# A change to a kernel

A Trainium2 kernel in raw Bass. Each change is traced through the code before it is run; then its result is given, and at the end why.

## The inputs

From the reference program:

~~~python
D_MODEL = 1024
BATCH = 1
SEQ = 256
DEPTH = 2
N_MIXERS = 2
N_NSA_LAYERS = (DEPTH + 1) // 2
N_HG_LAYERS = DEPTH // 2
EPS = 1e-6
ROPE_THETA = 10000.0
NSA_HEADS = 16
NSA_KV_GROUPS = 4
NSA_HPG = NSA_HEADS // NSA_KV_GROUPS
NSA_HEAD_DIM = D_MODEL // NSA_HEADS
NSA_Q_W = NSA_HEADS * NSA_HEAD_DIM
NSA_KV_W = NSA_KV_GROUPS * NSA_HEAD_DIM
NSA_IN = 2 * NSA_Q_W + 6 * NSA_KV_W + 3 * NSA_HEADS
CMP_BLOCK = 32
CMP_STRIDE = 16
CMP_HIDDEN = 4 * NSA_HEAD_DIM
SEL_BLOCK = 64
SEL_TOPK = 16
WINDOW = 512
NSA_QBLOCK = 128
HG_EXPAND = 128
HG_HEADS = D_MODEL // HG_EXPAND
HG_KDIM = HG_EXPAND
HG_VDIM = D_MODEL // HG_HEADS
HG_K_W = HG_HEADS * HG_KDIM
HG_V_W = HG_HEADS * HG_VDIM
HG_IN = 2 * HG_K_W + 2 * HG_V_W
HG_CHUNK = 64
kernel_name = "nsa_hgrn2_interleaved_hybrid"
_drawn_inputs = setup_inputs
def setup_inputs(seed: int = 0) -> dict:
    key = jax.random.key(seed)
    ks = jax.random.split(key, 16)
    nrm = lambda k, shape: jax.random.normal(k, shape, jnp.float32)
    w = lambda k, shape, fan_in: nrm(k, shape) * fan_in ** -0.5
    hd = NSA_HEAD_DIM
    return {
        "x": nrm(ks[0], (BATCH, SEQ, D_MODEL)),
        "norm_w": 1.0 + 0.01 * nrm(ks[1], (DEPTH, D_MODEL)),
        "nsa_w_in": w(ks[2], (N_NSA_LAYERS, D_MODEL, NSA_IN), D_MODEL),
        "nsa_pe_k": 0.02 * nrm(ks[3], (N_NSA_LAYERS, CMP_BLOCK, hd)),
        "nsa_pe_v": 0.02 * nrm(ks[4], (N_NSA_LAYERS, CMP_BLOCK, hd)),
        "nsa_wk1": w(ks[5], (N_NSA_LAYERS, CMP_BLOCK * hd, CMP_HIDDEN), CMP_BLOCK * hd),
        "nsa_wk2": w(ks[6], (N_NSA_LAYERS, CMP_HIDDEN, hd), CMP_HIDDEN),
        "nsa_wv1": w(ks[7], (N_NSA_LAYERS, CMP_BLOCK * hd, CMP_HIDDEN), CMP_BLOCK * hd),
        "nsa_wv2": w(ks[8], (N_NSA_LAYERS, CMP_HIDDEN, hd), CMP_HIDDEN),
        "nsa_w_out": w(ks[9], (N_NSA_LAYERS, NSA_Q_W, D_MODEL), NSA_Q_W),
        "hg_w_in": w(ks[10], (N_HG_LAYERS, D_MODEL, HG_IN), D_MODEL),
        "hg_lb_logits": 0.5 * nrm(ks[11], (DEPTH, HG_K_W)),
        "hg_norm": 1.0 + 0.01 * nrm(ks[12], (N_HG_LAYERS, HG_V_W)),
        "hg_w_out": w(ks[13], (N_HG_LAYERS, HG_V_W, D_MODEL), HG_V_W),
        "final_norm": 1.0 + 0.01 * nrm(ks[14], (D_MODEL,)),
    }
def setup_inputs(seed=0):
    import zlib
    import numpy as np
    out = dict(_drawn_inputs(seed))
    spreads = {}
    factors = {'norm_w': 6.819,
     'nsa_pe_k': 8.0,
     'nsa_pe_v': 32.893,
     'hg_norm': 60.462,
     'final_norm': 33.144}
    for name, (base, spread) in spreads.items():
        noise = np.random.default_rng([zlib.crc32(name.encode()), seed]).standard_normal(out[name].shape)
        drawn = base * np.exp(spread * noise) if base else spread * noise
        out[name] = __import__('jax').numpy.asarray(drawn.astype(out[name].dtype))
    for name, factor in factors.items():
        out[name] = (out[name] * factor).astype(out[name].dtype)
    return out
~~~

## The kernel

This version passes the check below. Parts that the changes do not touch are left out, as marked.

~~~python
from contextlib import ExitStack
import numpy as np
import concourse.bass as bass
from concourse import mybir
P = 128
D = 1024
S = 256
KT = D // P
TT = S // P
UW = 512
H, G, R, HD = 16, 4, 4, 64
CB, CS, NC, NP_ = 32, 16, 15, 32
CH = 256
HH = 8
EPS = 1e-6
NEG = -1e30
NQ = 4
LEVELS = [1, 2, 4, 8, 16, 32, 64]
F32 = mybir.dt.float32
FR = mybir.dt.float32r
BF16 = mybir.dt.bfloat16
U8 = mybir.dt.uint8
ALU = mybir.AluOpType
ACT = mybir.ActivationFunctionType
AX = mybir.AxisListType
NSA_Q, NSA_KC, NSA_KS, NSA_KW, NSA_GL, NSA_Z = 0, 1024, 1536, 2048, 2560, 2608
UNITS = [("nsa", NSA_KC), ("nsa", NSA_KS), ("nsa", NSA_KW), ("nsa", NSA_Q), ("nsa", NSA_Q + UW),
         ("nsa", NSA_Z), ("nsa", NSA_Z + UW), ("nsa_out", 0), ("nsa_out", UW),
         ("hg", 2048), ("hg", 2560), ("hg", 1024), ("hg", 0), ("hg", 1536), ("hg", 512),
         ("hg", 3072), ("hg", 3584), ("hg_out", 0), ("hg_out", UW)]
U_KC, U_KS, U_KW, U_Q0, U_Q1, U_Z0, U_Z1, U_O0, U_O1 = range(9)
V_V0, V_V1, V_F0, V_Q0, V_F1, V_Q1, V_Z0, V_Z1, V_O0, V_O1 = range(9, 19)
NRAW = 2
NS = 3
ITEMS = [(0, gp, 2 * gp + g2, rp, None) for gp in range(2) for g2 in range(2) for rp in range(2)]
ITEMS += [(1, gp, 2 * gp + g2, rp, b) for gp in range(2) for g2 in range(2) for rp in range(2)
          for b in range(2)]
NI = len(ITEMS)
JOBS = [(i, gp) for i in range(2) for gp in range(2)]
ITEM_JOB = [JOBS.index((it[0], it[1])) for it in ITEMS]
JOB_LAST = [max(n for n in range(NI) if ITEM_JOB[n] == j) for j in range(4)]
JOB_FIRST = [min(n for n in range(NI) if ITEM_JOB[n] == j) for j in range(4)]
Z_ORDER = [(V_Z0, 0), (V_Z1, 0), (V_Z0, 1), (V_Z1, 1)]
STEPS_L = ["diag"] + LEVELS
BEFORE = (4, 4, 2, 0, 1, 1, 0, 1, 3)
ACT_TURNS = ()
AMONG = (10, 11, 22)
def schedule():
    out = []
    def add(*step, banks=()):
        out.append((step, tuple(banks)))
    def pa(u, t, bank, slices=range(4)):
        for sl in slices:
            add("pa", u, t, sl, banks=(bank,))
    def pb(u, m2, bank, slices=range(4)):
        for sl in slices:
            add("pb", u, m2, sl, banks=(bank,))
    def stage(j):
        for half in range(2):
            add("stage", j, half, banks=(4 + half,))
    for t in range(TT):
        for q in range(2):
            add("hT", 0, t, q, banks=(4 + 2 * t + q,))
    pb(U_KC, 0, 0)
    pb(U_KC, 1, 1)
    pa(U_KS, 0, 2)
    pa(U_KS, 1, 3)
    stage(0)
    add("cmp1", 0, banks=(6,))
    pa(U_KW, 0, 0)
# ... lines 71 to 90 left out
    def filler(n):
        for _ in range(n):
            if fill:
                step, bank = fill.pop(0)
                add(*step, banks=(bank,))
# ... lines 96 to 159 left out
    for step, bank in zs:
# ... lines 161 to 173 left out
def bank_key(step):
    if step[0] in ("pa", "pb"):
        return step[:3]
    if step[0] == "pv":
        return ("pv", ITEM_JOB[step[1]])
    return step
SCHEDULE = schedule()
# ... lines 181 to 183 left out
    for n, (step, banks) in enumerate(SCHEDULE):
# ... lines 185 to 194 left out
USES, LAST = bank_uses()
UNIT_FIRST, UNIT_LAST = {}, {}
for _n, (_step, _) in enumerate(SCHEDULE):
# ... lines 198 to 200 left out
def split_places():
    places, before = ({}, {}), 0
    for u in range(2, len(UNITS)):
        free, used = UNIT_LAST[u - 2], UNIT_FIRST[u]
        for q in range(NQ):
            before = n = max(before, min(used - 1, free + SPREAD.get(u, SPREAD[0])[q]))
            assert n < used
            places[0].setdefault(n, []).append((u, q))
            places[1].setdefault(min(used - 1, n + LAG), []).append((u, q))
    return places
SPREAD = {0: (1, 3, 5, 7), 2: (8, 8, 9, 10), 7: (10, 18, 28, 38), 8: (30, 38, 46, 54), 18: (3, 4, 6, 7), 16: (1, 3, 7, 10), 10: (3, 5, 7, 9)}
GATED_LAG = 2
LAG = 1
SPLIT_HI_AT, SPLIT_LO_AT = split_places()
def program(nc, t_in, out):
    with ExitStack() as ctx:
        def sb(name, shape, dt=F32, scope=ctx):
            return scope.enter_context(nc.sbuf_tensor(name, shape, dt))
# ... lines 219 to 225 left out
        ident = sb("ident", [P, P])
        ident_r = sb("ident_r", [P, P], FR)
        ident_b = sb("ident_b", [P, P], BF16)
        tri_b = sb("tri_b", [P, P], BF16)
        rope = sb("rope", [P, 4, TT, HD])
        rope_c = sb("rope_c", [P, 2, HD])
        c_mask = sb("c_mask", [P, TT, NP_])
        c_valid = sb("c_valid", [P, TT])
        l_mask = sb("l_mask", [P, len(LEVELS), P], U8)
        pe_t = sb("pe_t", [P, 2, CS])
        w2 = sb("w2", [P, 2, 2, HD])
        lbl = sb("lbl", [P, 2, HH])
        lb = sb("lb", [P, 6, HH])
# ... lines 239 to 246 left out
        nsa = ExitStack()
# ... lines 248 to 250 left out
        q2 = sb("q2", [P, H, S], FR, nsa)
        k2 = sb("k2", [P, 2, 2, G, S], FR, nsa)
        v_tok = sb("v_tok", [P, TT, 2, G, HD], F32, nsa)
        l_land = v_tok[:].rearrange("p t b g d -> p (t b g d)")[:, 0:len(LEVELS) * P]
        kc_pad = sb("kc_pad", [P, 2, G, P], FR, nsa)
        vc_bd = sb("vc_bd", [P, 2, P], F32, nsa)
        zT = sb("zT", [P, KT, S], F32, nsa)
        xn = zT[:].rearrange("p k s -> p (k s)").rearrange("p (t d) -> p t d", t=TT)
# ... lines 259 to 261 left out
        rp = sb("rp", [P, 3, UW], F32, pre)
# ... lines 263 to 265 left out
        tri = kcr[:, 0:2].rearrange("p a d -> p (a d)")
        kcs = sb("kcs", [P, 2, P], FR, pre)
        wg = sb("wg", [P, KT, 48], F32, pre)
        wg_hi = sb("wg_hi", [P, KT, 48], FR, pre)
        wg_lo = sb("wg_lo", [P, KT, 48], FR, pre)
# ... lines 271 to 286 left out
        fg = sb("fg", [P, HH, S], F32, hg)
        ft = sb("ft", [P, HH, S], F32, hg)
        attn = sb("attn", [P, TT, HH, P], F32, hg)
        attx = sb("attx", [P, HH, P], F32, hg)
        v_hg = sb("v_hg", [P, TT, D], F32, hg)
        z_hg = sb("z_hg", [P, TT, D], F32, hg)
        y_hg = sb("y_hg", [P, TT, D], F32, hg)
        junk = sb("junk", [P, D], BF16, hg)
        hg.close()
        bank = [ctx.enter_context(nc.psum_tensor(f"bank{b}", [P, 512], F32)) for b in range(8)]
        def sem(name):
            return ctx.enter_context(nc.semaphore(name))
        raw_in = [sem(f"raw_in{i}") for i in range(NRAW)]
        first_in = [sem(f"first_in{q}") for q in range(NQ)]
        w1_in = [sem(f"w1_in{kv}") for kv in range(2)]
        x_in = [sem(f"x_in{t}") for t in range(TT)]
        const_in = sem("const_in")
        wg_in = sem("wg_in")
        g_in = [sem(f"g_in{i}") for i in range(4)]
        hi_done = sem("hi_done")
        lo_done = sem("lo_done")
        ident_in = sem("ident_in")
# ... lines 309 to 314 left out
        idents = sem("idents")
        eps_set = sem("eps_set")
        sumsq = sem("sumsq")
        root = sem("root")
        x_g = sem("x_g")
        rstd = sem("rstd")
        normed = sem("normed")
        r_ab = sem("r_ab")
# ... lines 323 to 328 left out
        wg_hi_d = sem("wg_hi_d")
        wg_lo_d = sem("wg_lo_d")
# ... lines 331 to 341 left out
        lb_v = sem("lb_v")
# ... lines 343 to 357 left out
        def wait_full(eng, key):
            b, k = USES[key]
            eng.wait_ge(filled[b], k + 1)
        def wait_taken(eng, key):
            b, k = USES[key]
            eng.wait_ge(drained[b], k + 1)
        def full(key):
            return filled[USES[key][0]]
        def taken(key):
            return drained[USES[key][0]]
        def bk(key):
            return bank[USES[key][0]]
        def wait_residual(eng, u, t):
            wait_taken(eng, ("pa", u, t))
            wait_taken(eng, ("pa", u + 1, t))
        def wait_unit_used(eng, u):
            wait_full(eng, bank_key(SCHEDULE[UNIT_LAST[u]][0]))
        def wait_pv(eng, it):
            if it == JOB_LAST[ITEM_JOB[it]]:
                wait_full(eng, ("pv", ITEM_JOB[it]))
            else:
                eng.wait_ge(pv_done, it + 1 - sum(j < it for j in JOB_LAST))
        def bc(ap, n, at):
            shape = list(ap.shape)
            return ap.unsqueeze(at).broadcast_to(shape[:at] + [n] + shape[at:])
        def level_totals(s, hh):
            hs = slice(4 * hh, 4 * hh + 4)
            if s == 1:
                return fg[:, hs]
            at = S - 2 * S // s
            return ft[:, hs, at:at + S // s]
        def skipped(lv):
            return LEVELS[lv - 1] if lv and LEVELS[lv - 1] >= 16 else 0
        def totals(s, hh):
            return level_totals(s, hh).rearrange("p h (b u) -> p h b u", u=2)
        def scale_item(pool, it):
            pool.wait_ge(scale_d, it + 1)
            nb = 4 if ITEMS[it][0] == 0 else 2
            v = lambda ap: ap.rearrange("p (a b) -> p a b", a=nb)
            pb_ = prob[:, it % (NS + 1)]
            nc.gpsimd.tensor_tensor(v(pb_), v(pb_), bc(scl[:, it, 0:nb], 512 // nb, 2),
                                    ALU.mult).then_inc(scaled, 1)
        def split_parts(u, q):
            if u not in (U_Z0, U_Z1):
                sl = slice(2 * q, 2 * q + 2)
                return [(w_hi[:, u % 2, sl], raw[:, u % NRAW, sl], w_lo[:, u % 2, sl])]
            tile = lambda w, kk: w[:, u % 2, kk].rearrange("p (r g d) -> p r g d", r=R, d=HD)
            return [(tile(w_hi, kk), raw[:, u % NRAW, kk].rearrange("p (g r d) -> p r g d", r=R, d=HD), tile(w_lo, kk))
                    for kk in (2 * q, 2 * q + 1)]
        CONST_LOADS = [(rope[:], t_in["c_rope"]), (rope_c[:], t_in["c_rope_c"]), (c_mask[:], t_in["c_mask"]),
                       (c_valid[:], t_in["c_valid"]), (tri, t_in["c_tri"]), (l_land, t_in["c_levels"].rearrange("p l q -> p (l q)")),
                       (pe_t[:], t_in["pe"]), (lbl[:], t_in["lb"]),
                       (w2[:, 0], t_in["w2k"].rearrange("(c p) d -> p c d", p=P)),
                       (w2[:, 1], t_in["w2v"].rearrange("(c p) d -> p c d", p=P))]
        N_CONST = len(CONST_LOADS)
        STAGE = [(U_KS, 0), (U_KS, 1), (U_KW, 0), (U_KW, 1), (U_Q0, 0), (U_Q0, 1), (U_Q1, 0), (U_Q1, 1)]
        block = ctx.enter_context(nc.Block())
        def load_w1(eng, kv):
            w = t_in["w1" + kv].rearrange("(a j d) h -> a d j h", a=2, d=HD)
            for a in range(2):
                eng.dma_start(w1[a * HD:(a + 1) * HD], w[a]).then_inc(w1_in["kv".index(kv)], 16)
        @block.sync
        def _(sp):
            sp.dma_start(x[:, 0], t_in["x"][0:P, :]).then_inc(x_in[0], 16)
            sp.dma_start(ident[:], t_in["ident"]).then_inc(ident_in, 16)
            for u, (kind, col) in enumerate(UNITS):
                if u == NRAW:
                    sp.dma_start(wg[:], t_in["nsa"][:, NSA_GL:NSA_Z].rearrange("(k p) n -> p k n", p=P)).then_inc(wg_in, 16)
                    for dst, src in CONST_LOADS:
                        sp.dma_start(dst, src).then_inc(const_in, 16)
                    load_w1(sp, "k")
                if u >= NRAW:
                    sp.wait_ge(lo_done, NQ * (u - NRAW + 1))
                dst = raw[:, u % NRAW]
                w = t_in[kind][:, col:col + UW]
# ... lines 433 to 451 left out
        def raw_count(u):
            return 16 * sum(4 if UNITS[m][0] == "nsa_out" else 2 for m in range(u % NRAW, u + 1, NRAW) if m)
        @block.tensor
        def _(pe):
            def mm(o, lhsT, rhs, start, stop):
                return nc.tensor.matmul(o, lhsT, rhs, start=start, stop=stop, skip_group_check=True)
            def parts(u, sl_first, kk):
                pe.wait_ge(lo_done, NQ * u + kk // 2 + 1)
            def act_ready(L, t, u):
                if u in (U_O0, U_O1):
                    pe.wait_ge(y_lo, 2 * t + 2)
                elif u in (V_O0, V_O1):
                    for q in range(2):
                        wait_taken(pe, ("yT", t, q))
                else:
                    for q in range(2):
                        wait_taken(pe, ("hT", L, t, q))
            for n, (step, banks) in enumerate(SCHEDULE):
                kind = step[0]
                key = bank_key(step)
                b, k = USES[key]
                ps = bank[b]
                first = not any(bank_key(s) == key for s, _ in SCHEDULE[:n])
                last_of_bank = LAST[key] == n
                if first and k > 0:
                    pe.wait_ge(drained[b], k)
                if kind == "hT":
                    _, L, t, q = step
                    pe.wait_ge(normed, TT * L + t + 1)
                    if n == 0:
                        pe.wait_ge(ident_in, 16)
                    src = xn[:, t] if L == 0 else xn_1 if t == 0 else y_hg[:, t]
                    for j in range(4):
# ... lines 485 to 648 left out
        HI_KEYS = [step for step, _ in SCHEDULE if step[0] in ("hT", "yT")]
        def squares(act, norm, t):
            unused = stg[:, 0].rearrange("p c q -> p (c q)") if norm == 0 else xn_1 if (norm, t) == (1, 0) else junk[:]
            nc.scalar.activation(unused, x[:, t], ACT.Square, accum_out=stat[:, norm, 0, t:t + 1]).then_inc(sumsq, 1)
            act.wait_ge(sumsq, TT * norm + t + 1)
            act.wait_ge(eps_set, 1)
            nc.scalar.activation(stat[:, norm, 1, t:t + 1], stat[:, norm, 0, t:t + 1], ACT.Sqrt,
                                 scale=1.0 / D, bias=eps_t[:]).then_inc(root, 1)
        @block.scalar
        def _(act):
            def split_hi(u, quarters=range(NQ)):
                if u >= 2:
                    wait_unit_used(act, u - 2)
                if u:
                    act.wait_ge(raw_in[u % NRAW], raw_count(u))
                for q in quarters:
                    if u == 0:
                        act.wait_ge(first_in[q], 16)
                    for dst, src, _ in split_parts(u, q):
                        m = nc.scalar.activation(dst, src, ACT.Copy)
                    m.then_inc(hi_done, 1)
            act.dma_start(x[:, 1], t_in["x"][P:2 * P, :]).then_inc(x_in[1], 16)
            act.wait_ge(eps_set, 1)
            nc.scalar.activation(rsum[:, 0, 0:1], eps_t[:], ACT.Sqrt).then_inc(act_step, 1)
# ... lines 673 to 676 left out
                squares(act, 0, t)
            for n, (step, _) in enumerate(SCHEDULE):
                kind, key = step[0], bank_key(step)
                if LAST[key] == n:
                    ps = bk(key)
                    if kind == "hT" or kind == "yT":
                        t, q = (step[2], step[3]) if kind == "hT" else (step[1], step[2])
                        wait_full(act, key)
                        nc.scalar.activation(h_hi[:, 4 * q:4 * q + 4, t * P:(t + 1) * P],
                                             ps[:].rearrange("p (k s) -> p k s", k=4), ACT.Copy).then_inc(taken_hi, 1)
                        if step == ("hT", 0, 0, 1):
                            split_hi(0, [0])
                        if step == ("hT", 0, 1, 1):
                            split_hi(0, range(1, NQ))
                            act.wait_ge(ident_in, 16)
                            nc.scalar.activation(ident_r[:], ident[:], ACT.Copy).then_inc(idents, 1)
                            nc.scalar.activation(ident_b[:], ident[:], ACT.Copy).then_inc(idents, 1)
                            split_hi(1)
                            act.wait_ge(wg_in, 16)
                            nc.scalar.activation(wg_hi[:], wg[:], ACT.Copy).then_inc(wg_hi_d, 1)
                            act.wait_ge(const_in, 16 * N_CONST)
                            nc.scalar.activation(tri_b[:], tri, ACT.Copy).then_inc(idents, 1)
                            nc.scalar.activation(l_mask[:].rearrange("p l q -> p (l q)"), l_land, ACT.Copy).then_inc(idents, 1)
                    elif kind == "pa" and step[1] in (U_KS, U_KW, U_Q0, U_Q1):
                        j = STAGE.index(step[1:3])
                        if j >= 2:
                            wait_full(act, ("stage", j - 2, 1))
                        act.wait_ge(r_sum, j + 1)
                        if step[1] in (U_KS, U_KW):
                            nc.scalar.activation(stg[:, j % 2, 0:4].rearrange("p g (u d) -> p g u d", u=2),
                                                 bc(rp[:, 2, 0:G * HD].rearrange("p (g d) -> p g d", d=HD), 2, 2), ACT.Copy).then_inc(r_hi, 1)
                        else:
                            nc.scalar.activation(stg[:, j % 2, :, 0:HD], rp[:, 2].rearrange("p (h d) -> p h d", d=HD), ACT.Copy).then_inc(r_hi, 1)
                    elif kind == "stage":
                        _, j, half = step
                        u, t = STAGE[j]
                        wait_full(act, key)
                        if u in (U_KS, U_KW):
                            dst = k2[:, half, (U_KS, U_KW).index(u), :, t * P:(t + 1) * P]
                        else:
                            h0 = 8 * (u - U_Q0) + 4 * half
                            dst = q2[:, h0:h0 + 4, t * P:(t + 1) * P]
                        nc.scalar.activation(dst, ps[:].rearrange("p (k s) -> p k s", k=4), ACT.Copy).then_inc(taken(key), 1)
                    elif kind == "cmp1":
                        if step[1]:
# ... lines 722 to 811 left out
                    elif kind == "pv":
                        i, gp = JOBS[key[1]]
                        half = (slice(None), slice(4 * gp, 4 * gp + 4), slice(i * P, (i + 1) * P))
                        wait_taken(act, key)
                        nc.scalar.activation(h_hi[half], oT[half], ACT.Copy).then_inc(y_hi, 1)
                    if key == ("pa", U_O1, 0):
                        wait_residual(act, U_O0, 0)
                        squares(act, 1, 0)
                        act.wait_ge(y_lo, 4)
                    if key == ("pa", U_O1, 1):
                        act.wait_ge(root, TT + 1)
                        wait_residual(act, U_O0, 1)
                        squares(act, 1, 1)
                    if kind == "pa" and step[1] == V_O0:
                        t = step[2]
                        wait_taken(act, key)
                        st = lambda k: stat[:, 2, k, t:t + 1]
                        nc.scalar.activation(junk[:, 0:UW], x[:, t, 0:UW], ACT.Square, accum_out=st(3)).then_inc(act_step, 1)
                        act.wait_ge(act_step, 2 + 2 * t)
                        nc.scalar.activation(st(4), st(3), ACT.Identity, scale=1.0 / D, bias=eps_t[:]).then_inc(act_step, 1)
# ... lines 832 to 841 left out
        def _(dve):
            steps = [0]
            def step_(ins):
                ins.then_inc(vec_step, 1)
                steps[0] += 1
            def settled():
                dve.wait_ge(vec_step, steps[0])
            V = nc.vector
            def split_lo(u, quarters=range(NQ)):
                for q in quarters:
                    dve.wait_ge(hi_done, NQ * u + q + 1)
                    for hi, src, lo in split_parts(u, q):
                        m = V.tensor_tensor(lo, src, hi.bitcast(F32), ALU.subtract)
                    m.then_inc(lo_done, 1)
            def gated_lo(job):
                i, gp = JOBS[job]
                half = (slice(None), slice(4 * gp, 4 * gp + 4), slice(i * P, (i + 1) * P))
                dve.wait_ge(y_hi, job + 1)
                V.tensor_tensor(h_lo[half], oT[half], h_hi[half].bitcast(F32), ALU.subtract).then_inc(y_lo, 1)
            def norm(nrm, t, dst, g_n, sig):
                dve.wait_ge(root, TT * nrm + t + 1)
                V.reciprocal(stat[:, nrm, 2, t:t + 1], stat[:, nrm, 1, t:t + 1]).then_inc(rstd, 1)
                dve.wait_ge(rstd, TT * nrm + t + 1)
                dve.wait_ge(g_in[g_n], 16)
                V.scalar_tensor_tensor(dst, x[:, t], stat[:, nrm, 2, t:t + 1], g_row[:], ALU.mult, ALU.mult).then_inc(sig, 1)
# ... lines 867 to 877 left out
                else:
                    V.tensor_tensor(scl[:, it, 0:2], rrec[:, it, 0:2], gv[:, :, 1 + br], ALU.mult).then_inc(scale_d, 1)
            V.memset(eps_t[:], EPS).then_inc(eps_set, 1)
            for t in range(TT):
                norm(0, t, xn[:, t], 0, normed)
            for n, (step, _) in enumerate(SCHEDULE):
                kind, key = step[0], bank_key(step)
                if LAST[key] == n:
                    ps = bk(key)
                    if kind == "hT" or kind == "yT":
                        t, q = (step[2], step[3]) if kind == "hT" else (step[1], step[2])
                        dve.wait_ge(taken_hi, HI_KEYS.index(step) + 1)
                        hs = (slice(None), slice(4 * q, 4 * q + 4), slice(t * P, (t + 1) * P))
                        V.tensor_tensor(h_lo[hs], ps[:].rearrange("p (k s) -> p k s", k=4), h_hi[hs].bitcast(F32),
                                        ALU.subtract).then_inc(taken(key), 1)
                        if step == ("hT", 0, 1, 1):
                            V.memset(flat[HD:P, :, :, :, NC:CS], 0.0).then_inc(flat_zero, 1)
                            dve.wait_ge(lo_done, 1)
                            split_lo(0, range(1, NQ))
                            split_lo(1)
                            dve.wait_ge(wg_hi_d, 1)
                            V.tensor_tensor(wg_lo[:], wg[:], wg_hi[:].bitcast(F32), ALU.subtract).then_inc(wg_lo_d, 1)
                            dve.wait_ge(const_in, 16 * N_CONST)
                            step_(V.tensor_tensor(lb[:, 0], lbl[:, 0], lbl[:, 1], ALU.max))
                            settled()
                            V.tensor_tensor(lb[:, 1:3], lbl[:], bc(lb[:, 0], 2, 1), ALU.subtract).then_inc(lb_v, 1)
                    elif kind == "pa" and step[1] in (U_KS, U_KW, U_Q0, U_Q1):
                        u, t = step[1], step[2]
                        j = STAGE.index((u, t))
                        is_k = u in (U_KS, U_KW)
                        nh = G if is_k else 8
                        if j == 0:
                            dve.wait_ge(const_in, 16 * N_CONST)
                        else:
                            dve.wait_ge(r_sum, j)
                        wait_full(dve, key)
# ... lines 914 to 919 left out
                        V.tensor_tensor(b_[:, :, 0:hf], xin[:, :, hf:HD], bc(si[:, 0:hf], nh, 1), ALU.mult)
                        if is_k:
                            V.tensor_tensor(b_[:, :, hf:HD], xin[:, :, 0:hf], bc(si[:, hf:HD], nh, 1), ALU.mult).then_inc(r_ab, 1)
                            dve.wait_ge(idents, 4)
                            V.tensor_copy(v_tok[:, t, (U_KS, U_KW).index(u)].rearrange("p g d -> p (g d)"), ps[:, G * HD:UW]).then_inc(taken(key), 1)
                        else:
                            V.tensor_tensor(b_[:, :, hf:HD], xin[:, :, 0:hf], bc(si[:, hf:HD], nh, 1), ALU.mult).then_inc(taken(key), 1)
                    elif key[0:2] == ("pb", U_KC):
                        kv = step[2]
# ... lines 929 to 1034 left out
                    elif kind == "pb" and step[1] in (V_F0, V_F1) and step[2] == 1:
                        hh = int(step[1] == V_F1)
                        for m2 in range(2):
                            wait_taken(dve, ("pb", step[1], m2))
                        for h in range(4 * hh, 4 * hh + 4):
                            m = V.tensor_scalar(fg[:, h], fg[:, h], lb[:, 5, h:h + 1], lb[:, 4, h:h + 1], ALU.mult, ALU.add)
# ... lines 1041 to 1043 left out
                    elif kind == "lev":
                        _, lv, hh, c = step
                        dst = attn[:, c, 4 * hh:4 * hh + 4]
                        src = ps[:].rearrange("p (h t) -> p h t", h=4)
                        wait_full(dve, key)
                        if lv == 0:
                            V.tensor_tensor(dst, src, bc(ident[:], 4, 1), ALU.mult).then_inc(taken(key), 1)
                        else:
                            s = LEVELS[lv - 1]
                            keys = slice(0, P - skipped(lv))
                            cut = lambda ap: ap.rearrange("p h (b u s) -> p h b u s", u=2, s=s)[:, :, :, 1]
                            dve.wait_ge(idents, 4)
                            V.copy_predicated(cut(dst[keys]), cut(bc(l_mask[:, lv - 1], 4, 1)[keys]), cut(src[keys])).then_inc(taken(key), 1)
                        if c == 1:
                            hs = slice(4 * hh, 4 * hh + 4)
# ... lines 1059 to 1099 left out
        def _(pool):
            GP = nc.gpsimd
            row = lambda ap: ap.unsqueeze(0).broadcast_to([P, D])
            pool.dma_start(g_row[:], row(t_in["norm_w"][0])).then_inc(g_in[0], 16)
            pool.wait_ge(hi_done, 1)
            for hi, src, lo in split_parts(0, 0):
                m = GP.tensor_tensor(lo, src, hi.bitcast(F32), ALU.subtract)
            m.then_inc(lo_done, 1)
            GP.memset(hidT[:], 0.0).then_inc(zeros, 1)
            GP.memset(kc_pad[:].bitcast(F32), 0.0).then_inc(zeros, 1)
            GP.memset(vc_bd[:], 0.0).then_inc(zeros, 1)
            pool.wait_ge(normed, TT)
            pool.dma_start(g_row[:], row(t_in["norm_w"][1])).then_inc(g_in[2], 16)
            for n, (step, _) in enumerate(SCHEDULE):
                kind, key = step[0], bank_key(step)
                if LAST[key] == n:
                    if kind == "pa" and step[1] in (U_KS, U_KW, U_Q0, U_Q1):
                        u, t = step[1], step[2]
                        j = STAGE.index((u, t))
                        is_k = u in (U_KS, U_KW)
                        w = (G if is_k else 8) * HD
                        if is_k:
                            pool.wait_ge(r_ab, j + 1)
                        else:
                            wait_taken(pool, key)
                        if j:
                            pool.wait_ge(r_lo, j)
                        GP.tensor_tensor(rp[:, 2, 0:w], rp[:, 0, 0:w], rp[:, 1, 0:w], ALU.add).then_inc(r_sum, 1)
                        pool.wait_ge(r_hi, j + 1)
# ... lines 1129 to 1150 left out
                    elif kind == "lev" and step[1] >= 1 and step[3] == 1:
# ... lines 1152 to 1160 left out
                        half = kb[:, 4 * hh:4 * hh + 4].rearrange("p h (b u s) -> p h b u s", u=2, s=s)[:, :, :, 0]
                        GP.tensor_tensor(half, half, bc(totals(s, hh)[:, :, :, 1], s, 3), ALU.mult).then_inc(kb_up, 1)
                    elif kind == "pa" and step[1] in (V_Z0, V_Z1):
                        u, t = step[1], step[2]
                        wait_taken(pool, key)
                        pool.wait_ge(g_in[1], 16)
                        zs = z_hg[:, t, (u - V_Z0) * UW:(u - V_Z0 + 1) * UW]
                        GP.tensor_tensor(zs, zs, g_row[:, (u - V_Z0) * UW:(u - V_Z0 + 1) * UW], ALU.mult).then_inc(z_g, 1)
                        if u == V_Z1 and t == 1:
                            pool.wait_ge(z_g, 4)
                            pool.dma_start(g_row[:], row(t_in["final_norm"])).then_inc(g_in[3], 16)
                    if key == ("hT", 1, 1, 1):
                        pool.wait_ge(normed, 2 * TT)
                        pool.dma_start(g_row[:], row(t_in["hg_norm"])).then_inc(g_in[1], 16)
def shape_constants():
    f = np.float32
    half = HD // 2
    inv = (f(10000.0) ** (-np.arange(half, dtype=f) / f(half))).astype(f)
    def table(pos, scale):
        ang = pos.astype(f)[:, None] * inv[None, :]
        co, si = np.cos(ang), np.sin(ang)
        return np.concatenate([co, co], 1) * f(scale), np.concatenate([-si, si], 1) * f(scale)
    pos = np.arange(S)
    q, k = table(pos, HD ** -0.5), table(pos, 1.0)
    rope = np.stack([q[0], q[1], k[0], k[1]]).astype(f)
    rope = rope.reshape(4, TT, P, HD).transpose(2, 0, 1, 3)
    end = np.arange(NP_) * CS + CB - 1
    c = table(end, 1.0)
    rope_c = np.tile(np.stack(c, 1), (G, 1, 1)).astype(f)
    seen = (end[None, :] <= pos[:, None]) & (np.arange(NP_) < NC)[None, :]
    c_mask = np.where(seen, 0.0, NEG).astype(f).reshape(TT, P, NP_).transpose(1, 0, 2)
    c_valid = seen.any(1).astype(f).reshape(TT, P).T
    a = np.arange(P)
    tri = np.where(a[None, :] <= a[:, None], 0.0, NEG).astype(f)
    lm = np.stack([(a[:, None] // (2 * s) == a[None, :] // (2 * s)) & (a[:, None] // s % 2 == 0) & (a[None, :] // s % 2 == 1)
                   for s in LEVELS], 1).astype(f)
    return {"c_ident": np.eye(P, dtype=f), "c_rope": rope, "c_rope_c": rope_c, "c_mask": c_mask, "c_valid": c_valid,
            "c_tri": tri, "c_levels": lm}
def kernel(x, norm_w, nsa_w_in, nsa_pe_k, nsa_pe_v, nsa_wk1, nsa_wk2, nsa_wv1, nsa_wv2, nsa_w_out,
# ... lines 1200 to 1215 left out
    t_in = {k[3:]: nc.dram_tensor(k, v.shape, mybir.dt.from_np(v.dtype), kind="ExternalInput").ap() for k, v in arrays.items()}
    t_in["ident"] = t_in["c_ident"]
    out = nc.dram_tensor("out", (S, D), F32, kind="ExternalOutput").ap()
# ... lines 1219 to 1222 left out
~~~

## The check

Each version is built for the chip and then run in the instruction-level simulator with its race detector on. The run must end, and the outputs must be finite and agree with the reference within bounds. A version can fail by a data race, a semaphore race, a deadlock, NaN or inf, wrong values, a read of memory that it has not written, or a refusal by the build. The simulator fills memory that was never written with NaN and refuses most reads of bytes that still belong to an earlier tile. The race detector takes semaphore waits and drains, with what follows from them, as order. Queue order serves between TensorE's matmuls and transposes, except in the row-tile case below; on another engine it does not order a compute instruction's write after an earlier compute instruction's read, whatever the distance. It also counts as data races, when nothing orders them, two engines on one PSUM bank and 32-partition quadrant, reads included; two matmuls from different row tiles of one tiling mode into one bank and quadrant; and two Pool instructions in which different Q7 cores both read or both write the same 16 partitions, the cores being counted from each operand's start partition. A wait on an engine's compute instruction covers its earlier compute instructions. Most reads of SBUF or PSUM bytes last written under another tensor's name are refused, padding included.

## Change 1, to the kernel above

~~~diff
--- before.py
+++ after.py
@@ -15,6 +15,7 @@
 EPS = 1e-6
 NEG = -1e30
 NQ = 4
+IDLE = (7, 6)
 LEVELS = [1, 2, 4, 8, 16, 32, 64]
 F32 = mybir.dt.float32
 FR = mybir.dt.float32r
@@ -24,11 +25,11 @@
 ACT = mybir.ActivationFunctionType
 AX = mybir.AxisListType
 NSA_Q, NSA_KC, NSA_KS, NSA_KW, NSA_GL, NSA_Z = 0, 1024, 1536, 2048, 2560, 2608
-UNITS = [("nsa", NSA_KC), ("nsa", NSA_KS), ("nsa", NSA_KW), ("nsa", NSA_Q), ("nsa", NSA_Q + UW),
+UNITS = [("nsa", NSA_KS), ("nsa", NSA_KC), ("nsa", NSA_KW), ("nsa", NSA_Q), ("nsa", NSA_Q + UW),
          ("nsa", NSA_Z), ("nsa", NSA_Z + UW), ("nsa_out", 0), ("nsa_out", UW),
          ("hg", 2048), ("hg", 2560), ("hg", 1024), ("hg", 0), ("hg", 1536), ("hg", 512),
          ("hg", 3072), ("hg", 3584), ("hg_out", 0), ("hg_out", UW)]
-U_KC, U_KS, U_KW, U_Q0, U_Q1, U_Z0, U_Z1, U_O0, U_O1 = range(9)
+U_KS, U_KC, U_KW, U_Q0, U_Q1, U_Z0, U_Z1, U_O0, U_O1 = range(9)
 V_V0, V_V1, V_F0, V_Q0, V_F1, V_Q1, V_Z0, V_Z1, V_O0, V_O1 = range(9, 19)
 NRAW = 2
 NS = 3
@@ -44,7 +45,7 @@
 STEPS_L = ["diag"] + LEVELS
 BEFORE = (4, 4, 2, 0, 1, 1, 0, 1, 3)
 ACT_TURNS = ()
-AMONG = (10, 11, 22)
+AMONG = (10, 22)
 def schedule():
     out = []
     def add(*step, banks=()):
@@ -58,13 +59,17 @@
     def stage(j):
         for half in range(2):
             add("stage", j, half, banks=(4 + half,))
-    for t in range(TT):
-        for q in range(2):
-            add("hT", 0, t, q, banks=(4 + 2 * t + q,))
+    add("idle", 0)
+    for q in range(2):
+        add("hT", 0, 0, q, banks=(4 + q,))
+    add("idle", 1)
+    pa(U_KS, 0, 2, range(0, 2))
+    for q in range(2):
+        add("hT", 0, 1, q, banks=(6 + q,))
+    pa(U_KS, 0, 2, range(2, 4))
+    pa(U_KS, 1, 3)
     pb(U_KC, 0, 0)
     pb(U_KC, 1, 1)
-    pa(U_KS, 0, 2)
-    pa(U_KS, 1, 3)
     stage(0)
     add("cmp1", 0, banks=(6,))
     pa(U_KW, 0, 0)
@@ -208,7 +213,7 @@
             places[0].setdefault(n, []).append((u, q))
             places[1].setdefault(min(used - 1, n + LAG), []).append((u, q))
     return places
-SPREAD = {0: (1, 3, 5, 7), 2: (8, 8, 9, 10), 7: (10, 18, 28, 38), 8: (30, 38, 46, 54), 18: (3, 4, 6, 7), 16: (1, 3, 7, 10), 10: (3, 5, 7, 9)}
+SPREAD = {0: (1, 3, 5, 7), 2: (8, 8, 9, 10), 7: (10, 18, 28, 38), 8: (30, 38, 46, 54), 18: (3, 3, 6, 7), 16: (1, 3, 9, 10), 10: (3, 5, 7, 9)}
 GATED_LAG = 2
 LAG = 1
 SPLIT_HI_AT, SPLIT_LO_AT = split_places()
@@ -251,7 +256,6 @@
         q2 = sb("q2", [P, H, S], FR, nsa)
         k2 = sb("k2", [P, 2, 2, G, S], FR, nsa)
         v_tok = sb("v_tok", [P, TT, 2, G, HD], F32, nsa)
-        l_land = v_tok[:].rearrange("p t b g d -> p (t b g d)")[:, 0:len(LEVELS) * P]
         kc_pad = sb("kc_pad", [P, 2, G, P], FR, nsa)
         vc_bd = sb("vc_bd", [P, 2, P], F32, nsa)
         zT = sb("zT", [P, KT, S], F32, nsa)
@@ -287,6 +291,7 @@
         fg = sb("fg", [P, HH, S], F32, hg)
         ft = sb("ft", [P, HH, S], F32, hg)
         attn = sb("attn", [P, TT, HH, P], F32, hg)
+        l_land = attn[:].rearrange("p t h q -> p (t h q)")[:, 0:len(LEVELS) * P]
         attx = sb("attx", [P, HH, P], F32, hg)
         v_hg = sb("v_hg", [P, TT, D], F32, hg)
         z_hg = sb("z_hg", [P, TT, D], F32, hg)
@@ -301,6 +306,9 @@
         w1_in = [sem(f"w1_in{kv}") for kv in range(2)]
         x_in = [sem(f"x_in{t}") for t in range(TT)]
         const_in = sem("const_in")
+        rope_in = sem("rope_in")
+        levels_in = sem("levels_in")
+        masks_cast = sem("masks_cast")
         wg_in = sem("wg_in")
         g_in = [sem(f"g_in{i}") for i in range(4)]
         hi_done = sem("hi_done")
@@ -316,6 +324,7 @@
         eps_set = sem("eps_set")
         sumsq = sem("sumsq")
         root = sem("root")
+        rp_zero = sem("rp_zero")
         x_g = sem("x_g")
         rstd = sem("rstd")
         normed = sem("normed")
@@ -404,8 +413,8 @@
             tile = lambda w, kk: w[:, u % 2, kk].rearrange("p (r g d) -> p r g d", r=R, d=HD)
             return [(tile(w_hi, kk), raw[:, u % NRAW, kk].rearrange("p (g r d) -> p r g d", r=R, d=HD), tile(w_lo, kk))
                     for kk in (2 * q, 2 * q + 1)]
-        CONST_LOADS = [(rope[:], t_in["c_rope"]), (rope_c[:], t_in["c_rope_c"]), (c_mask[:], t_in["c_mask"]),
-                       (c_valid[:], t_in["c_valid"]), (tri, t_in["c_tri"]), (l_land, t_in["c_levels"].rearrange("p l q -> p (l q)")),
+        CONST_LOADS = [(rope_c[:], t_in["c_rope_c"]), (c_mask[:], t_in["c_mask"]),
+                       (c_valid[:], t_in["c_valid"]), (tri, t_in["c_tri"]),
                        (pe_t[:], t_in["pe"]), (lbl[:], t_in["lb"]),
                        (w2[:, 0], t_in["w2k"].rearrange("(c p) d -> p c d", p=P)),
                        (w2[:, 1], t_in["w2v"].rearrange("(c p) d -> p c d", p=P))]
@@ -421,6 +430,8 @@
             sp.dma_start(x[:, 0], t_in["x"][0:P, :]).then_inc(x_in[0], 16)
             sp.dma_start(ident[:], t_in["ident"]).then_inc(ident_in, 16)
             for u, (kind, col) in enumerate(UNITS):
+                if u == 1:
+                    sp.dma_start(rope[:], t_in["c_rope"]).then_inc(rope_in, 16)
                 if u == NRAW:
                     sp.dma_start(wg[:], t_in["nsa"][:, NSA_GL:NSA_Z].rearrange("(k p) n -> p k n", p=P)).then_inc(wg_in, 16)
                     for dst, src in CONST_LOADS:
@@ -469,6 +480,12 @@
             for n, (step, banks) in enumerate(SCHEDULE):
                 kind = step[0]
                 key = bank_key(step)
+                if kind == "idle":
+                    if step[1] == 0:
+                        pe.wait_ge(rp_zero, 1)
+                    for _ in range(IDLE[step[1]]):
+                        mm(bank[0][:, 0:S], rp[:, 0, 0:P], rp[:, 0, 0:S], True, True)
+                    continue
                 b, k = USES[key]
                 ps = bank[b]
                 first = not any(bank_key(s) == key for s, _ in SCHEDULE[:n])
@@ -677,7 +694,7 @@
                 squares(act, 0, t)
             for n, (step, _) in enumerate(SCHEDULE):
                 kind, key = step[0], bank_key(step)
-                if LAST[key] == n:
+                if LAST.get(key) == n:
                     ps = bk(key)
                     if kind == "hT" or kind == "yT":
                         t, q = (step[2], step[3]) if kind == "hT" else (step[1], step[2])
@@ -685,18 +702,12 @@
                         nc.scalar.activation(h_hi[:, 4 * q:4 * q + 4, t * P:(t + 1) * P],
                                              ps[:].rearrange("p (k s) -> p k s", k=4), ACT.Copy).then_inc(taken_hi, 1)
                         if step == ("hT", 0, 0, 1):
-                            split_hi(0, [0])
+                            split_hi(0)
                         if step == ("hT", 0, 1, 1):
-                            split_hi(0, range(1, NQ))
                             act.wait_ge(ident_in, 16)
                             nc.scalar.activation(ident_r[:], ident[:], ACT.Copy).then_inc(idents, 1)
                             nc.scalar.activation(ident_b[:], ident[:], ACT.Copy).then_inc(idents, 1)
                             split_hi(1)
-                            act.wait_ge(wg_in, 16)
-                            nc.scalar.activation(wg_hi[:], wg[:], ACT.Copy).then_inc(wg_hi_d, 1)
-                            act.wait_ge(const_in, 16 * N_CONST)
-                            nc.scalar.activation(tri_b[:], tri, ACT.Copy).then_inc(idents, 1)
-                            nc.scalar.activation(l_mask[:].rearrange("p l q -> p (l q)"), l_land, ACT.Copy).then_inc(idents, 1)
                     elif kind == "pa" and step[1] in (U_KS, U_KW, U_Q0, U_Q1):
                         j = STAGE.index(step[1:3])
                         if j >= 2:
@@ -707,6 +718,11 @@
                                                  bc(rp[:, 2, 0:G * HD].rearrange("p (g d) -> p g d", d=HD), 2, 2), ACT.Copy).then_inc(r_hi, 1)
                         else:
                             nc.scalar.activation(stg[:, j % 2, :, 0:HD], rp[:, 2].rearrange("p (h d) -> p h d", d=HD), ACT.Copy).then_inc(r_hi, 1)
+                        if key == ("pa", U_KS, 1):
+                            act.wait_ge(wg_in, 16)
+                            nc.scalar.activation(wg_hi[:], wg[:], ACT.Copy).then_inc(wg_hi_d, 1)
+                            act.wait_ge(const_in, 16 * N_CONST)
+                            nc.scalar.activation(tri_b[:], tri, ACT.Copy).then_inc(idents, 1)
                     elif kind == "stage":
                         _, j, half = step
                         u, t = STAGE[j]
@@ -814,6 +830,9 @@
                         half = (slice(None), slice(4 * gp, 4 * gp + 4), slice(i * P, (i + 1) * P))
                         wait_taken(act, key)
                         nc.scalar.activation(h_hi[half], oT[half], ACT.Copy).then_inc(y_hi, 1)
+                    if key == ("pb", V_F0, 0):
+                        act.wait_ge(levels_in, 16)
+                        nc.scalar.activation(l_mask[:].rearrange("p l q -> p (l q)"), l_land, ACT.Copy).then_inc(masks_cast, 1)
                     if key == ("pa", U_O1, 0):
                         wait_residual(act, U_O0, 0)
                         squares(act, 1, 0)
@@ -878,11 +897,11 @@
                 else:
                     V.tensor_tensor(scl[:, it, 0:2], rrec[:, it, 0:2], gv[:, :, 1 + br], ALU.mult).then_inc(scale_d, 1)
             V.memset(eps_t[:], EPS).then_inc(eps_set, 1)
-            for t in range(TT):
-                norm(0, t, xn[:, t], 0, normed)
+            V.memset(rp[:, 0, 0:S], 0.0).then_inc(rp_zero, 1)
+            norm(0, 0, xn[:, 0], 0, normed)
             for n, (step, _) in enumerate(SCHEDULE):
                 kind, key = step[0], bank_key(step)
-                if LAST[key] == n:
+                if LAST.get(key) == n:
                     ps = bk(key)
                     if kind == "hT" or kind == "yT":
                         t, q = (step[2], step[3]) if kind == "hT" else (step[1], step[2])
@@ -892,22 +911,18 @@
                                         ALU.subtract).then_inc(taken(key), 1)
                         if step == ("hT", 0, 1, 1):
                             V.memset(flat[HD:P, :, :, :, NC:CS], 0.0).then_inc(flat_zero, 1)
-                            dve.wait_ge(lo_done, 1)
+                        if step == ("hT", 0, 0, 1):
+                            split_lo(0, [0])
+                            norm(0, 1, xn[:, 1], 0, normed)
                             split_lo(0, range(1, NQ))
-                            split_lo(1)
-                            dve.wait_ge(wg_hi_d, 1)
-                            V.tensor_tensor(wg_lo[:], wg[:], wg_hi[:].bitcast(F32), ALU.subtract).then_inc(wg_lo_d, 1)
-                            dve.wait_ge(const_in, 16 * N_CONST)
-                            step_(V.tensor_tensor(lb[:, 0], lbl[:, 0], lbl[:, 1], ALU.max))
-                            settled()
-                            V.tensor_tensor(lb[:, 1:3], lbl[:], bc(lb[:, 0], 2, 1), ALU.subtract).then_inc(lb_v, 1)
                     elif kind == "pa" and step[1] in (U_KS, U_KW, U_Q0, U_Q1):
                         u, t = step[1], step[2]
                         j = STAGE.index((u, t))
                         is_k = u in (U_KS, U_KW)
                         nh = G if is_k else 8
                         if j == 0:
-                            dve.wait_ge(const_in, 16 * N_CONST)
+                            dve.wait_ge(rope_in, 16)
+                            dve.wait_ge(rp_zero, 1)
                         else:
                             dve.wait_ge(r_sum, j)
                         wait_full(dve, key)
@@ -920,8 +935,16 @@
                         V.tensor_tensor(b_[:, :, 0:hf], xin[:, :, hf:HD], bc(si[:, 0:hf], nh, 1), ALU.mult)
                         if is_k:
                             V.tensor_tensor(b_[:, :, hf:HD], xin[:, :, 0:hf], bc(si[:, hf:HD], nh, 1), ALU.mult).then_inc(r_ab, 1)
-                            dve.wait_ge(idents, 4)
                             V.tensor_copy(v_tok[:, t, (U_KS, U_KW).index(u)].rearrange("p g d -> p (g d)"), ps[:, G * HD:UW]).then_inc(taken(key), 1)
+                            if j == 0:
+                                split_lo(1)
+                            if j == 1:
+                                dve.wait_ge(wg_hi_d, 1)
+                                V.tensor_tensor(wg_lo[:], wg[:], wg_hi[:].bitcast(F32), ALU.subtract).then_inc(wg_lo_d, 1)
+                                dve.wait_ge(const_in, 16 * N_CONST)
+                                step_(V.tensor_tensor(lb[:, 0], lbl[:, 0], lbl[:, 1], ALU.max))
+                                settled()
+                                V.tensor_tensor(lb[:, 1:3], lbl[:], bc(lb[:, 0], 2, 1), ALU.subtract).then_inc(lb_v, 1)
                         else:
                             V.tensor_tensor(b_[:, :, hf:HD], xin[:, :, 0:hf], bc(si[:, hf:HD], nh, 1), ALU.mult).then_inc(taken(key), 1)
                     elif key[0:2] == ("pb", U_KC):
@@ -1047,12 +1070,12 @@
                         src = ps[:].rearrange("p (h t) -> p h t", h=4)
                         wait_full(dve, key)
                         if lv == 0:
+                            dve.wait_ge(masks_cast, 1)
                             V.tensor_tensor(dst, src, bc(ident[:], 4, 1), ALU.mult).then_inc(taken(key), 1)
                         else:
                             s = LEVELS[lv - 1]
                             keys = slice(0, P - skipped(lv))
                             cut = lambda ap: ap.rearrange("p h (b u s) -> p h b u s", u=2, s=s)[:, :, :, 1]
-                            dve.wait_ge(idents, 4)
                             V.copy_predicated(cut(dst[keys]), cut(bc(l_mask[:, lv - 1], 4, 1)[keys]), cut(src[keys])).then_inc(taken(key), 1)
                         if c == 1:
                             hs = slice(4 * hh, 4 * hh + 4)
@@ -1101,10 +1124,6 @@
             GP = nc.gpsimd
             row = lambda ap: ap.unsqueeze(0).broadcast_to([P, D])
             pool.dma_start(g_row[:], row(t_in["norm_w"][0])).then_inc(g_in[0], 16)
-            pool.wait_ge(hi_done, 1)
-            for hi, src, lo in split_parts(0, 0):
-                m = GP.tensor_tensor(lo, src, hi.bitcast(F32), ALU.subtract)
-            m.then_inc(lo_done, 1)
             GP.memset(hidT[:], 0.0).then_inc(zeros, 1)
             GP.memset(kc_pad[:].bitcast(F32), 0.0).then_inc(zeros, 1)
             GP.memset(vc_bd[:], 0.0).then_inc(zeros, 1)
@@ -1112,7 +1131,7 @@
             pool.dma_start(g_row[:], row(t_in["norm_w"][1])).then_inc(g_in[2], 16)
             for n, (step, _) in enumerate(SCHEDULE):
                 kind, key = step[0], bank_key(step)
-                if LAST[key] == n:
+                if LAST.get(key) == n:
                     if kind == "pa" and step[1] in (U_KS, U_KW, U_Q0, U_Q1):
                         u, t = step[1], step[2]
                         j = STAGE.index((u, t))
@@ -1170,7 +1189,9 @@
                             pool.wait_ge(z_g, 4)
                             pool.dma_start(g_row[:], row(t_in["final_norm"])).then_inc(g_in[3], 16)
                     if key == ("hT", 1, 1, 1):
+                        wait_full(pool, key)
                         pool.wait_ge(normed, 2 * TT)
+                        pool.dma_start(l_land, t_in["c_levels"].rearrange("p l q -> p (l q)")).then_inc(levels_in, 16)
                         pool.dma_start(g_row[:], row(t_in["hg_norm"])).then_inc(g_in[1], 16)
 def shape_constants():
     f = np.float32
~~~

### Trace

1. The diff, hunk by hunk.
 - `IDLE = (7, 6)`: a new constant.
 - `UNITS`: U_KS becomes unit 0 and U_KC becomes unit 1.
 - `AMONG` and `SPREAD`: placement numbers only.
 - `schedule`: two `idle` steps with no banks. `hT` for t=1 (banks 6, 7) moves between halves of `pa(U_KS, 0)` in bank 2. `pb(U_KC)` comes after `pa(U_KS)`.
 - `l_land` moves from `v_tok` to `attn`.
 - Semaphores: `rope_in`, `levels_in`, `masks_cast`, `rp_zero` are new.
 - `CONST_LOADS`: loses rope and levels. The sync queue loads rope at u == 1, and Pool loads levels after ("hT",1,1,1).
 - PE: `idle` does fp32 matmuls from `rp[:, 0]` into bank 0, then `continue`.
 - `LAST.get` on ACT, DVE and Pool.
 - ACT: `split_hi(0)` moves up, the wg and tri casts move to ("pa", U_KS, 1), and the mask cast moves to ("pb", V_F0, 0).
 - DVE: an `rp` memset, `norm(0, 1)` later, splits moved, and waits on `idents` 4 dropped in favour of one on `masks_cast`.
 - Pool: its quarter of unit 0's low split is removed.

2. Idle steps and bookkeeping. SCHEDULE[0] is now ("idle", 0), SCHEDULE[1] is ("hT",0,0,0), SCHEDULE[2] is ("hT",0,0,1), and SCHEDULE[3] is ("idle", 1). On PE the `continue` precedes `b, k = USES[key]`, so no lookup is made for an idle key. The other engines use `LAST.get(key) == n`, which gives None against a number. The body of `bank_uses` is partly left out; nothing printed makes it fail for empty banks.

3. Idle matmul operands. `rp[:, 0, 0:P]` is [128, 128] and `rp[:, 0, 0:S]` is [128, 256], both F32. The output is 256 fp32 columns of bank 0, within one bank. The bytes come from `V.memset(rp[:, 0, 0:S], 0.0).then_inc(rp_zero, 1)`, which PE waits for at idle 0. Does DVE overwrite `rp` while idle 1 still reads? At j == 0 DVE executes `wait_full(dve, key)` for ("pa", U_KS, 0), whose matmuls follow idle 1 on PE, so that wait covers the reads. Bank 0's next writer is `pb(U_KC, 0, 0)`, also on TensorE, and the Trainium skill's PSUM page says matmul writes land in issue order. Closed.

4. The first transposes with the shifted numbering. The unchanged PE code for `hT` is:
 `pe.wait_ge(normed, TT * L + t + 1)`, then `if n == 0: pe.wait_ge(ident_in, 16)`.
 Before the change n was 0 at ("hT",0,0,0), so PE waited for the ident load there. Now n = 0 is the idle step, which leaves through `continue` before this test. At ("hT",0,0,0) n is 1 and the test is false; at every later `hT` it is false too. The `ident_in` wait is thus never issued by this code on PE. Is the load ordered before the transposes by some other chain?

5. The chain into ("hT",0,0,0), by hand. PE waits `rp_zero` ≥ 1, which comes from a DVE memset with only `eps_t` before it. PE then waits `normed` ≥ 1. That comes from `norm(0, 0, ...)`, which waits `root` ≥ 1, `rstd` ≥ 1 and `g_in[0]` ≥ 16. `root` comes from ACT `squares(act, 0, 0)`, which waits `sumsq` and `eps_set`. Its x load arrives through `x_in`, presumably in the few lines left out before it. None of the printed links is `ident_in`.
 The printed ACT wait on `ident_in` sits in the `("hT", 0, 1, 1)` branch, after `wait_full` on PE's fourth transpose step, too late to help.

6. Could queue order save it? The sync queue issues `x[:, 0]` first and `ident` second. Landing of x says nothing about ident: the skill's DMA page states that two DMAs, even through one engine, are not ordered, and that the completion semaphore is the ordering available. Here ident is also the later of the two. So the DMA write of `ident` and the TensorE read of it in ("hT",0,0,0) have no order between them. The transposes need an identity operand, `ident` is F32 like `xn`, and `ident_r` and `ident_b` are cast only after ("hT",0,1,1). The operand line itself is in the part left out, but the old `ident_in` wait at exactly this place matches that reading. Finding: a race on `ident`.

7. Would this instead be an unwritten read? ident is 64 KiB and is issued at the start. The first transpose waits for x, a Square over 1024 columns, a Sqrt, a reciprocal and a multiply. By timing the load has probably landed, so values would be right; the missing order is what gets reported.

8. Remaining places: the low split. With Pool's share gone, `lo_done` 1 to 4 come from DVE: `split_lo(0, [0])`, then `norm(0, 1, ...)`, then quarters 1 to 3. ACT's `split_hi(0)` needs only `first_in`. PE's `pa` slices 0 and 1 wait for `lo_done`, and `hT` t=1 waits `normed` ≥ 2; neither DVE source waits on those PE steps. `split_lo(1)` follows at j == 0 and needs `hi_done` up to 8 from ACT, issued before ACT's `r_hi`. No cycle.

9. Constants. DVE reads `rope` from j = 0 after `rope_in`. `const_in` is waited at j == 1, and ("pb", U_KC) steps come later in the schedule, so `pe_t` readers there are covered. `idents` now reaches 3 instead of 4; both printed waits for 4 are removed. Other waits may be in left-out lines and are not guessed at.

10. `l_land` in `attn`. Pool waits for ("hT",1,1,1) full and `normed` 4 before the DMA, so PE's earlier reads of the aliased bytes are done, and the layer-1 norms depend on the O units, which need `y_lo` 4. ACT casts after `levels_in` 16. DVE's first write of `attn` (lv == 0) waits `masks_cast`, and later `copy_predicated` reads of `l_mask` follow that wait on DVE. Closed on printed lines.

11. Weighing. The only fault found is step 4's: the renumbering disables the guard `if n == 0` without any visible edit to it. It holds on every schedule, because the missing wait does not depend on timing, and it is met at the first transpose. An unwritten read is possible only if the ident load is very late. The forecast is a data race between the `ident` load and the first TensorE transpose.

Verdict before the run: it fails with a data race (chance of passing: 4 in 100).

### Result

The version failed with a data race.

~~~text
RaceCondition: Single-core race (core 0)
READ(ident) without proper synchronization with prior op WRITE(ident) that updates ident_in to 16, but this READ only waited on ident_in >= 0. The prior op is SDMA packets on HWDGE queue of SP (qSPDynamicHW) engines 0,1,2,3,4,5,6,7,8,9,10,11,12,13,14,15 (#1 on engine 0).
Prior Instruction I-53 :  SP DMACopy out=[dt.float32@ident_set:[[128, 128], [1, 128]]] in=[dt.float32@in_c_ident_set:[[128, 128], [1, 128]]] queue=qSPDynamicHW mode=Copy oob_is_err=True cce_op=AluOpType.bypass single_packet=False ant_dge_precooked=True  update:S[ident_in]+=16
Current Instruction I-147 :  PE Matmult wait:S[normed]>=1 out=[dt.float32@bank4_set:[[512, 128], [1, 128]]] in=[dt.float32@ident_set:[[128, 128], [1, 128]], dt.float32@zT_set:[[2048, 128], [1, 128]]] start_tensor_calc=True stop_tensor_calc=True is_transpose=True tile_size=(128, 128) tile_position=(0, 0) 
~~~

## Trying a fix

Step 4 found this fault. The message's I-147 is the bank 4 transpose of ("hT", 0, 0, 0), which reads `ident` after `normed` >= 1 alone; `ident_in` >= 0 is the wait that `if n == 0` no longer issues. I-53 is the unordered load.

~~~diff
--- before.py
+++ after.py
@@ -496,5 +496,5 @@
                     _, L, t, q = step
                     pe.wait_ge(normed, TT * L + t + 1)
-                    if n == 0:
+                    if step == ("hT", 0, 0, 0):
                         pe.wait_ge(ident_in, 16)
                     src = xn[:, t] if L == 0 else xn_1 if t == 0 else y_hg[:, t]
~~~

The wait now goes by the step's name, so TensorE issues it before its first transpose, and its later reads of `ident` follow. The sync queue starts that load with no wait before it, so no cycle arises and no count changes. The risk is a second fault that the first hid: a left-out wait for `idents` 4, or the order between the later `tri_b` cast and the writes of `kcr`, which shares bytes with `tri`. A pass is more likely than not. Chance of passing: 77 in 100.

The patched version passed the check.

The patched version passed the check; it was not run on a chip. The patch cures the fault: TensorE waits for the full load before its first read of `ident`, and nothing of the change is given up. The pass also answers, for the simulator, the forecast's two doubts, both about left-out lines: a wait for `idents` 4, and the order between the `tri_b` cast and writes of `kcr`.

## Why change 1 failed

The deciding rule is in the Trainium skill's DMA page: only the full completion count shows that the data landed, and two DMAs on one queue are not ordered. In the passing kernel ("hT", 0, 0, 0) was entry 0 of the schedule, so the guard on the index fired there. On a chip nothing would hold PE back either, so a stale identity is possible; how often it would occur was not measured.

The trace in hindsight. Steps 4 to 6 decided it. The message confirms the operand that step 6 had to infer from a left-out line. Step 7's guess that the load had probably landed is timing only, not run. Step 2 rested on the partly left-out `bank_uses`, and step 5 on the left-out `x_in` lines; the simulator reached I-147, so the build accepted the idle steps. The trace named no second fault, and the patched version, with only this guard changed, passed.

To carry over. When a step is inserted at the front of a schedule list, check every guard that tests the loop index, such as `n == 0`: the wait it carries is lost if the new first step does not reach the guard, whether it leaves the loop body early or takes another branch.
